# A change to a kernel

A Trainium2 kernel in raw Bass. Each change is traced through the code before it is run; then its result is given, and at the end why.

## The inputs

From the reference program:

~~~python
D_MODEL = 1024
BATCH = 1
SEQ = 256
DEPTH = 2
N_A_LAYERS = DEPTH // 2
N_B_LAYERS = DEPTH - N_A_LAYERS
CONV_WIDTH = 3
FFN_HIDDEN = -(-8 * D_MODEL // (3 * 256)) * 256
N_HEADS = 16
N_KV_GROUPS = 4
HEADS_PER_GROUP = N_HEADS // N_KV_GROUPS
HEAD_DIM = 64
L_CMP = 32
D_CMP = 16
L_SLC = 64
N_SEL = 16
WINDOW = 512
CMP_HIDDEN = 256
Q_BLOCK = 64
N_KV_SETS = 6
RMS_EPS = 1e-5
NEG_INF = -1e30
FORCE_BONUS = 1e4
DEPTH_2 = 1
ATTN_WIDTH = D_MODEL // 2
ATTN_HEAD_DIM = 64
N_ATTN_HEADS = ATTN_WIDTH // ATTN_HEAD_DIM
MLSTM_WIDTH = D_MODEL - ATTN_WIDTH
N_MLSTM_HEADS = 4
MLSTM_HEAD_DIM = MLSTM_WIDTH // N_MLSTM_HEADS
MLSTM_CHUNK = 64
CONV_WIDTH_2 = 4
DILATED_PATTERNS = ((128, 1), (512, 4), (2048, 16))
ATTN_BLOCK = 128
ATTN_SCALE = ATTN_HEAD_DIM ** -0.5
D_FF = ((8 * D_MODEL // 3 + 255) // 256) * 256
N_MOD = 6
RMS_EPS_2 = 1e-6
IN_COLS = sum(IN_SPLITS)
_drawn_inputs = setup_inputs
def setup_inputs(seed=0):
    out = dict(first_inputs(seed))
    for name, value in second_inputs(seed + 1).items():
        if name != "x":
            out[name + "_2"] = value
    return out
def setup_inputs(seed=0):
    import zlib
    import numpy as np
    out = dict(_drawn_inputs(seed))
    spreads = {}
    factors = {'kv_norm': 7.14,
     'cmp_pe_k': 8.0,
     'cmp_pe_v': 8.0,
     'b_norm': 8.0,
     'f_norm': 2.959,
     'g_mix_2': 4.337,
     'b_conv_2': 64.0,
     'b_igate_2': 200.0,
     'q_norm_g_2': 8.0,
     'k_norm_g_2': 8.0,
     'mlstm_norm_g_2': 19.65,
     'g_ffn_2': 4.078}
    for name, (base, spread) in spreads.items():
        noise = np.random.default_rng([zlib.crc32(name.encode()), seed]).standard_normal(out[name].shape)
        drawn = base * np.exp(spread * noise) if base else spread * noise
        out[name] = __import__('jax').numpy.asarray(drawn.astype(out[name].dtype))
    for name, factor in factors.items():
        out[name] = (out[name] * factor).astype(out[name].dtype)
    return out
~~~

## The kernel

This version passes the check below. Parts that the changes do not touch are left out, as marked.

~~~python
from contextlib import ExitStack
import concourse.bass as bass
from concourse import mybir
F32 = mybir.dt.float32
F32R = mybir.dt.float32r
ALU = mybir.AluOpType
ACT = mybir.ActivationFunctionType
AX_X = mybir.AxisListType.X
P = 128
T = 256
TT = T // P
D = 1024
KT = D // P
FFN = 2816
FT = FFN // P
# ... lines 16 to 40 left out
FFNS = (F0, F1, F2)
# ... lines 42 to 46 left out
def plan_chunks():
    chunks, chunk_of = [], {}
    def steps(first, n, pair):
        for g in range(first, first + n, 2):
# ... lines 51 to 67 left out
CHUNKS, CHUNK_OF = plan_chunks()
def layer_kernel(nc, t, out, last_stage=7):
# ... lines 70 to 72 left out
    def sem(name):
        return ctx.enter_context(nc.semaphore(name))
    g_raw = sb("g_raw", [P, 2, KT, 512])
    g_hi = sb("g_hi", [P, 2, KT, 256], F32R)
# ... lines 77 to 85 left out
    gu = sb("gu", [P, 2, 2, T])
# ... lines 87 to 175 left out
    vc_blk = sb("vc_blk", [P, NH, HD], on=over_b)
    hid_cmp = sb("hid_cmp", [P, 2, 2, NG, 16], on=over_b)
    kc_blk = sb("kc_blk", [P, NG, 2, 16], on=over_b)
    w2_k = sb("w2_k", [P, 2, 2, HD], on=over_b)
    w2_v = sb("w2_v", [P, 2, HD], on=over_b)
    over_b.close()
    over_b = ExitStack()
    dil_hi = sb("dil_hi", [P, 4, T], F32R, on=over_b)
    dil_lo = sb("dil_lo", [P, 4, T], F32R, on=over_b)
    e_dil = sb("e_dil", [P, 4, 384], on=over_b)
    pt_dil = sb("pt_dil", [P, 768], on=over_b)
    rows = sb("rows", [NM, 7, T], on=over_b)
    ones_row = sb("ones_row", [NM, T], on=over_b)
    decay = sb("decay", [P, NM, 384], on=over_b)
    l_emt = sb("l_emt", [P, T], on=over_b)
    l_den = sb("l_den", [P, T], on=over_b)
    l_root = sb("l_root", [P, T], on=over_b)
    l_sq = sb("l_sq", [P, NM, T], on=over_b)
    l_out = sb("l_out", [P, NM, T], on=over_b)
    mix = sb("mix", [P, NM, T], on=over_b)
    over_b.close()
    sb("over_b_extent", [P, 12288])
    ps = ctx.enter_context(nc.psum_tensor("ps", [P, 8, 512], F32))
    first_hi, first_lo = sem("first_hi"), sem("first_lo")
    x_loaded, par_loaded, side_loaded = [sem("x_loaded%d" % j) for j in range(4)], sem("par_loaded"), sem("side_loaded")
    second_loaded = [sem("second_loaded0"), sem("second_loaded1")]
    g_loaded, first_loaded = [sem("g_loaded0"), sem("g_loaded1")], [sem("first_loaded%d" % j) for j in range(4)]
    d_loaded = [sem("d_loaded0"), sem("d_loaded1")]
    ada_loaded = [sem("ada_loaded0"), sem("ada_loaded1")]
    w2_loaded, pad_made, kc_zeroed = sem("w2_loaded"), sem("pad_made"), sem("kc_zeroed")
    stored = sem("stored")
    consts = sem("consts")
    g_hi_made, g_lo_made = sem("g_hi_made"), sem("g_lo_made")
    d_hi_made, d_lo_made = sem("d_hi_made"), sem("d_lo_made")
    side_hi, side_lo = sem("side_hi"), sem("side_lo")
    g_done, g_evac = sem("g_done"), sem("g_evac")
    d_done, tail_done = sem("d_done"), sem("tail_done")
    opa_hi_made, opa_made = sem("opa_hi_made"), sem("opa_made")
    opb_hi_made, opb_made = sem("opb_hi_made"), sem("opb_made")
    ahead_hi_made, ahead_lo_made = sem("ahead_hi_made"), sem("ahead_lo_made")
    xin_hi_made, xin_made = sem("xin_hi_made"), sem("xin_made")
    csil_made = sem("csil_made")
    ada_turned = sem("ada_turned")
    fold_made, cmp_tok_copied, cmp_turned = sem("fold_made"), sem("cmp_tok_copied"), sem("cmp_turned")
    ada_added, ada_summed, mod_made = sem("ada_added"), sem("ada_summed"), sem("mod_made")
    res_added = sem("res_added")
    sq_made, ss_done, rms_made = sem("sq_made"), sem("ss_done"), sem("rms_made")
    y_made = sem("y_made")
    sq_added, ms_made = sem("sq_added"), sem("ms_made")
    c_copied = sem("c_copied")
    cross_copied, gu_summed = sem("cross_copied"), sem("gu_summed")
    gu_made, gate_scaled, k_copied, r_turned = sem("gu_made"), sem("gate_scaled"), sem("k_copied"), sem("r_turned")
    silu_made, hid_made, hid_hi_made, hid_lo_made = (sem("silu_made"), sem("hid_made"),
                                                     sem("hid_hi_made"), sem("hid_lo_made"))
    kv_copied = sem("kv_copied")
    b_cmp_made, cmp_hid_done, cmp_hid_silu = sem("b_cmp_made"), sem("cmp_hid_done"), sem("cmp_hid_silu")
    kc_done, kc_made = sem("kc_done"), sem("kc_made")
    gate_done, gate_exp, gate_turned, gates_copied = (sem("gate_done"), sem("gate_exp"), sem("gate_turned"),
                                                      sem("gates_copied"))
    cs_done, cs_shift, cs_exp, cs_made = sem("cs_done"), sem("cs_shift"), sem("cs_exp"), sem("cs_made")
    pct_done, pct_made = sem("pct_done"), sem("pct_made")
    bias_made = sem("bias_made")
    scored, shifted, exp_made, scaled = sem("scored"), sem("shifted"), sem("exp_made"), sem("scaled")
    pt_done, pt_copied, pv_done = sem("pt_done"), sem("pt_copied"), sem("pv_done")
    comb_done = sem("comb_done")
    act_evac, conv_tapped, conv_made = sem("act_evac"), sem("conv_tapped"), sem("conv_made")
    qk_sq, qk_ss, qk_root, qk_made = sem("qk_sq"), sem("qk_ss"), sem("qk_root"), sem("qk_made")
    if_done, if_in, if_abs = sem("if_done"), sem("if_in"), sem("if_abs")
    rows_made, a_turned, a_made = sem("rows_made"), sem("a_turned"), sem("a_made")
    emt_cast, arg_cast, arg_made, decay_made, emt_made = (sem("emt_cast"), sem("arg_cast"), sem("arg_made"),
                                                          sem("decay_made"), sem("emt_made"))
    ls_done, ls_made, num_done, lsq_made = sem("ls_done"), sem("ls_made"), sem("num_done"), sem("lsq_made")
    den_done, den_sq, lss_done, lms_made = sem("den_done"), sem("den_sq"), sem("lss_done"), sem("lms_made")
    lroot_made, lroot_cast, mix_made = sem("lroot_made"), sem("lroot_cast"), sem("mix_made")
    dve_own = sem("dve_own")
    conv_ready_made = sem("conv_ready_made")
    c_basic, c_block1 = 7, 7 + 23
    c_gain = c_block1 + 9
    c_comb, c_dil = c_gain + 3, c_gain + 3 + 6
    def halves(ap):
        return ap.rearrange("p k (two n) -> p k two n", two=2)
    def pair(bank, n=T):
        return ps[:, bank, 0:2 * n].rearrange("p (a n) -> p a n", a=2)
    def evacs(g):
        return g + 1 - FT * sum(g >= f + FT for f in FFNS) - max(0, min(MO - MX_ACT, g + 1 - MX_ACT))
    def gbank(g):
        return 6 if g in (QG + 2, QG + 3, WO) else 4 + g % 4
    def token_view(tile):
        return tile[:, :, :].rearrange("p k t -> p (k t)").rearrange("p (a d) -> p a d", a=TT)
    def w1_view(slot):
        return g_raw[:, slot, :, :].rearrange("p k n -> p (k n)").rearrange("p (l n) -> p l n", l=16)
    def par_col(name, i=0, n=1):
        return par[:, ROWS[name] + i:ROWS[name] + i + n]
    def raw_step(g):
        c = CHUNK_OF[g]
        return raw_cols(c % 2, g % 2, CHUNKS[c][0] == "pair")
    def raw_cols(slot, half, paired):
        if paired:
            return halves(g_raw[:, slot, :, :])[:, :, :, half * P:(half + 1) * P]
        return g_raw[:, slot, :, half * 256:(half + 1) * 256]
    def part_view(parts, g, paired):
# ... lines 277 to 280 left out
    r_next = gu[:, 0, 0, :]
    r_sq = gu[:, 0, 1, :]
    pct = gu[:, 0, :, :]
    gate_row = gu[0:48, 0, 0, :]
    vrep = gu[:, 1, :, :]
    mod_rows = (e_odd[:, 1, :], gu[:, :, :, :].rearrange("p a b t -> p (a b t)")[:, 0:768])
# ... lines 287 to 297 left out
    def gate_and_up(g):
        return ps[:, 4 + 2 * (g % 2):6 + 2 * (g % 2), :]
    HI_COLS, LO_COLS, BOTH_COLS = slice(0, T), slice(T, 2 * T), slice(0, 2 * T)
    def kv_tiles(s):
        return gu[:, s % 4 // 2 if s >= 2 else s, :, :]
# ... lines 303 to 332 left out
    def weight_of(g):
# ... lines 334 to 336 left out
        for first, n, w in ((BG, 4, t["a_w_in"][0]), (AO, 4, t["a_w_out"][0]), (KV, 6, t["w_kv"]),
                            (QG, 4, t["b_w_qg"][0]), (WO, 4, t["b_w_o"][0]),
                            (MX, 14, t["w_in_2"][0]), (MO, 4, t["w_out_2"][0])):
            if first <= g < first + n:
                return w, None, 256 * (g - first), None
# ... lines 342 to 353 left out
    def _(sp):
# ... lines 355 to 383 left out
        def load_ffn(f):
            c0, g0, d0, dc0 = CHUNK_OF[FFNS[f]], FFNS[f], FT * f, FT // 2 * f
            for c in range(3):
                load_g(c0 + c)
                if c == 0 and f > 0:
                    sp.wait_ge(g_done, (WO if f == 1 else MO) + 1)
# ... lines 390 to 394 left out
            with sp.Fori(0, 4) as i:
                for r in range(2):
                    sp.wait_ge(g_hi_made, i * 4 + (g0 + 4 + 2 * r))
                    sp.wait_ge(g_lo_made, i * 4 + (g0 + 4 + 2 * r))
                    load_pair((c0 + 3 + r) % 2, wa, wb, i * 512 + 256 * (3 + r), i * 512 + 256 * (3 + r))
                    sp.wait_ge(d_hi_made, i * 4 + (d0 + 4 + 2 * r))
                    sp.wait_ge(d_lo_made, i * 4 + (d0 + 4 + 2 * r))
# ... lines 402 to 445 left out
    def _(pool):
# ... lines 447 to 461 left out
        def load_ada(first, last):
            for m in range(first, last):
# ... lines 464 to 480 left out
        const(pool.tensor_scalar(cd, cd, 15.5, None, ALU.add))
# ... lines 482 to 505 left out
        pool.tensor_tensor(fold, ident[:, 0:64], ident[:, 64:128], ALU.add).then_inc(fold_made, 1)
# ... lines 507 to 514 left out
        if last_stage >= 5:
# ... lines 516 to 518 left out
            const(pool.tensor_scalar(gain_sq[:, :, :], gain_sq[:, :, :], 1e-6, None, ALU.add))
# ... lines 520 to 532 left out
            const(pool.tensor_tensor(dil_count[:, :], dil_count[:, :], dil_mask[:, :], ALU.add))
# ... lines 534 to 540 left out
    def _(act):
        def split_g(g):
# ... lines 543 to 546 left out
            if g >= 2:
                act.wait_ge(g_done, g - 1)
            paired = CHUNKS[c][0] == "pair"
            act.activation(part_view(g_hi, g, paired), raw_step(g), ACT.Copy).then_inc(g_hi_made, 1)
        def split_ahead(g, buf):
            c = CHUNK_OF[g]
            act.wait_ge(g_loaded[c % 2], 32 * (c // 2 + 1))
            act.activation(buf[:, :, :], raw_step(g)[:, 0:4, :], ACT.Copy).then_inc(ahead_hi_made, 1)
        def split_rest(g):
            paired = CHUNKS[CHUNK_OF[g]][0] == "pair"
            act.wait_ge(g_done, g - 1)
            act.activation(part_view(g_hi, g, paired)[:, 4:8], raw_step(g)[:, 4:8], ACT.Copy).then_inc(g_hi_made, 1)
        def gained_hi(n, j, buf, signal, gain, first=0):
            piece_ready(act, n, j)
            for k in (2 * j, 2 * j + 1):
                act.activation(buf[:, k, :], xres[:, k, :], ACT.Identity, scale=par_col(gain, first + k)).then_inc(signal, 1)
        def squares(n, j):
            piece_ready(act, n, j)
            act.activation(ybuf[:, 2 * j:2 * j + 2, :], xres[:, 2 * j:2 * j + 2, :], ACT.Square).then_inc(sq_made, 1)
        def root(n):
            act.wait_ge(ss_done, n + 1)
            e = 1 if n == 6 else 0
            act.activation(rstd[:, :], ps[:, 0, 0:T], ACT.Sqrt, scale=1.0 / D, bias=eps[:, e:e + 1]).then_inc(rms_made, 1)
        def product_and_gained(first, n, buf, signal, gain, gain_first):
            for s in range(4):
                if s < 3:
                    act.wait_ge(g_done, first + s + 1)
                    split_g(first + s + 2)
                if s >= 1:
                    gained_hi(n, s - 1, buf, signal, gain, gain_first)
                    squares(n, s - 1)
            gained_hi(n, 3, buf, signal, gain, gain_first)
            split_g(first + 5)
            squares(n, 3)
        def hi_of_y(fills):
            for buf, signal, y0, bias in fills:
                for k in range(KT):
                    act.wait_ge(y_made, y0 + k + 1)
                    if bias is None:
                        act.activation(buf[:, k, :], ybuf[:, k, :], ACT.Copy).then_inc(signal, 1)
                    else:
                        act.activation(buf[:, k, :], ybuf[:, k, :], ACT.Identity, bias=mod_col(bias + k)).then_inc(signal, 1)
        def split_d(dslot, slot, loaded, free, j):
            act.wait_ge(d_loaded[slot], loaded)
            if free is not None:
                act.wait_ge(d_done, free)
            act.activation(d_hi[:, dslot, :], d_raw[:, slot, j, :], ACT.Copy).then_inc(d_hi_made, 1)
        def ffn(f):
            g0, d0, c0, dc0 = FFNS[f], FT * f, CHUNK_OF[FFNS[f]], FT // 2 * f
            def step(i, r, tail=False, first=False, ahead=False):
                s4 = i * 4
                g = gu[:, r % 2, 0, :]
                def silu():
                    act.wait_ge(gu_made, s4 + (d0 + r + 1))
                    if f < 2:
                        act.activation(g, g, ACT.Silu).then_inc(silu_made, 1)
                    else:
                        act.activation(g, g, ACT.Silu, bias=shift_cols(r % 2)[:, 0:1]).then_inc(silu_made, 1)
                if f < 2:
                    act.wait_ge(g_done, s4 + (g0 + r + 1))
                    if not first or d0 + r >= 2:
                        act.wait_ge(hid_lo_made, s4 + (d0 + r - 1))
                    act.activation(gu[:, r % 2, :, :], gate_and_up(r)[:, :, T:2 * T], ACT.Copy).then_inc(cross_copied, 1)
                else:
                    silu()
                if not tail and not ahead:
                    c = c0 + (r + 2) // 2
                    act.wait_ge(g_loaded[c % 2], i * 32 + 32 * (c // 2 + 1))
                    act.wait_ge(g_done, s4 + (g0 + r + 1))
                    act.activation(part_view(g_hi, g0 + r, True), raw_cols(c % 2, r % 2, True),
                                   ACT.Copy).then_inc(g_hi_made, 1)
                if f < 2:
                    silu()
                act.wait_ge(hid_made, s4 + (d0 + r + 1))
                if not first or d0 + r >= 2:
                    act.wait_ge(d_done, s4 + (d0 + r - 1))
                act.activation(hid_hi[:, r % 2, :], gu[:, r % 2, 1, :], ACT.Copy).then_inc(hid_hi_made, 1)
                c = dc0 + r // 2
                if not ahead or f == 2:
                    free = None if first and d0 + r < 2 else s4 + (d0 + r - 1)
                    split_d(r % 2, c % 2, i * 16 + 16 * (c // 2 + 1), free, r % 2)
                if tail:
                    split_g(g0 + 20 + r + 2)
            split_g(g0 + 2)
            if f < 2:
                for r in range(2):
                    c = dc0 + r // 2
                    split_d(r % 2, c % 2, 16 * (c // 2 + 1), None if d0 + r < 2 else d0 + r - 1, r % 2)
            root((1, 3, 6)[f])
            if f == 2:
                act.activation(small[:, 12:14], eps[:, 0:2], ACT.Silu)
            split_g(g0 + 3)
            for r in range(4):
                step(0, r, first=True, ahead=r < 2)
            with act.Fori(1, 5) as i:
                for r in range(4):
                    step(i, r)
            for r in range(2):
                step(5, r, tail=True)
        act.dma_start(par[:, :], t["params"]).then_inc(par_loaded, 16)
        for j in range(4):
            act.dma_start(xres[:, 2 * j:2 * j + 2, :], t["x"][:, 2 * j:2 * j + 2, :]).then_inc(x_loaded[j], 16)
        act.wait_ge(consts, c_basic)
        act.activation(small[:, 12:14], eps[:, 0:2], ACT.Sqrt)
        act.wait_ge(par_loaded, 16)
        for q in range(4):
            ks = slice(2 * q, 2 * q + 2)
            gained_hi(0, q, opa_hi, opa_hi_made, "a_norm")
            act.wait_ge(first_loaded[q], 32)
            for s in range(2):
                act.activation(part_view(g_hi, s, True)[:, ks], raw_step(s)[:, ks],
                               ACT.Copy).then_inc(first_hi if q < 3 else g_hi_made, 1)
        for j in range(4):
            squares(0, j)
        for h in range(2):
            ks = slice(4 * h, 4 * h + 4)
            act.wait_ge(second_loaded[h], 32)
            if h == 0:
                act.wait_ge(g_done, CV + 1)
            act.activation(part_view(g_hi, 2, True)[:, ks], raw_step(2)[:, ks],
                           ACT.Copy).then_inc(g_hi_made if h else first_hi, 1)
        split_g(CV + 3)
        root(0)
        for i in range(8):
            act.wait_ge(g_done, CV + i + 1)
            if i >= 2:
                act.wait_ge(g_evac, i - 1)
            act.activation(gu[:, i % 2, 0, :], ps[:, gbank(CV + i), 0:T], ACT.Copy).then_inc(c_copied, 1)
# ... lines 675 to 678 left out
        act.activation(qg_hi[:, :, :], qg_raw[:, :, :], ACT.Copy).then_inc(side_hi, 1)
        act.activation(if_hi[:, :, 0:NM], if_raw[:, :, 0:NM], ACT.Copy)
        act.activation(if_hi[:, :, 32:36], if_raw[:, :, NM:2 * NM], ACT.Copy).then_inc(side_hi, 1)
        for s in range(4):
            split_g(BG + s + 2)
            act.wait_ge(g_evac, BG + s + 1)
            act.activation(opb_hi[:, 2 * s:2 * s + 2, :], ybuf[:, 2 * s:2 * s + 2, :], ACT.Copy).then_inc(opb_hi_made, 1)
# ... lines 686 to 688 left out
        if last_stage >= 3:
# ... lines 690 to 698 left out
            def pad_copies(s):
# ... lines 700 to 703 left out
                act.activation(x[0:HD, :, 0, 0:T], tiles[0:HD], ACT.Copy)
                act.activation(x[HD:P, :, 0, 0:T - 1], tiles[0:HD, :, 1:T], ACT.Copy).then_inc(kv_copied, 1)
            def key_copies(s):
# ... lines 707 to 709 left out
                act.activation(k[0:HD, :, 0, :], tiles[0:HD], ACT.Copy)
                act.activation(k[HD:P, :, 0, :], tiles[0:HD], ACT.Copy).then_inc(kv_copied, 1)
# ... lines 712 to 717 left out
            def tokens_copy(w):
                act.wait_ge(cmp_hid_done, w + 1)
                act.activation(hid_tok(w), ps[:, w, 0:256], ACT.Copy).then_inc(cmp_tok_copied, 1)
# ... lines 721 to 751 left out
            def compressed_copy(q):
                act.wait_ge(pct_done, q + 1)
                act.activation(pct[:, q, :], ps[:, 6 if q else 7, 0:T], ACT.Copy).then_inc(pct_made, 1)
            for j in range(1, NH // 2 + 2):
# ... lines 756 to 759 left out
                if j >= 2:
                    act.wait_ge(pv_done, 2 * j - 2)
                    act.activation(opa_hi[:, j - 2, :], ps[:, 7, 0:T], ACT.Copy).then_inc(opa_hi_made, 1)
                if 1 <= j < NH // 2 + 1:
                    for q in range(3):
# ... lines 765 to 767 left out
                        act.activation(pt_buf[:, 512 * q:512 * q + 512], ps[:, 4 + q % 2, :], ACT.Copy).then_inc(pt_copied, 1)
# ... lines 769 to 783 left out
        if last_stage >= 5:
# ... lines 785 to 792 left out
            def evac_values(s):
                act.wait_ge(g_done, MX + s + 1)
                n = s // 2 % 2
                v = v_a if s < 8 else v_m
                act.activation(v[:, :, n * T:(n + 1) * T], pair(gbank(MX + s)), ACT.Copy).then_inc(act_evac, 1)
            def evac_conv(s):
                n = (s - 5) // 2
                act.wait_ge(g_done, MX + s + 1)
                if n >= 1:
                    act.wait_ge(conv_made, n)
                act.activation(zpad[:, :, 4:T + 4], pair(gbank(MX + s)), ACT.Copy).then_inc(act_evac, 1)
# ... lines 804 to 809 left out
            def evac_gate(s):
                act.wait_ge(g_done, MX + s + 1)
# ... lines 812 to 834 left out
            def dil_copies(p):
# ... lines 836 to 838 left out
                act.activation(pt_dil[:, 0:512], ps[:, 2, :], ACT.Copy).then_inc(pt_copied, 1)
                act.wait_ge(pt_done, PT_NSA + 2 * p + 2)
                act.activation(pt_dil[:, 512:768], ps[:, 3, 0:T], ACT.Copy).then_inc(pt_copied, 1)
            def dil_out(p):
                act.wait_ge(pv_done, NH + 2 * p + 2)
                act.activation(dil_hi[:, p, :], ps[:, 3, T:2 * T], ACT.Copy).then_inc(opa_hi_made, 1)
# ... lines 845 to 915 left out
        if last_stage >= 6:
# ... lines 917 to 937 left out
            for m in range(NM):
                act.wait_ge(mix_made, m + 1)
                act.activation(opa_hi[:, 4 + m, :], mix[:, m, :], ACT.Copy).then_inc(opa_hi_made, 1)
            act.wait_ge(lss_done, 4)
            for g in (F2, F2 + 1):
                c = CHUNK_OF[g]
                act.wait_ge(g_loaded[c % 2], 32 * (c // 2 + 1))
                act.activation(part_view(g_hi, g, True)[:, 0:4], raw_step(g)[:, 0:4], ACT.Copy).then_inc(ahead_hi_made, 1)
            act.wait_ge(mod_made, 2)
            for s in range(5):
                if s < 4:
                    act.wait_ge(g_done, MO + s + 1)
                if s < 3:
                    split_rest(MO + s + 2)
                if s == 0:
                    act.activation(xin_hi[:, :, T:T + 2], mod[:, 24:32].unsqueeze(2).to_broadcast([P, KT, 2]), ACT.Copy)
# ... lines 954 to 969 left out
    def _(dve):
# ... lines 971 to 975 left out
        def split_g(g):
# ... lines 977 to 980 left out
            dve.tensor_tensor(part_view(g_lo, g, paired), raw_step(g), part_view(g_hi, g, paired).bitcast(F32),
# ... lines 982 to 986 left out
        def split_rest(g):
            paired = CHUNKS[CHUNK_OF[g]][0] == "pair"
            dve.wait_ge(g_hi_made, g + 1)
            dve.tensor_tensor(part_view(g_lo, g, paired)[:, 4:8], raw_step(g)[:, 4:8],
                              part_view(g_hi, g, paired)[:, 4:8].bitcast(F32), ALU.subtract).then_inc(g_lo_made, 1)
        def add_squares(n, pieces=(1, 2, 3)):
            for j in pieces:
                dve.wait_ge(sq_made, 4 * norm_index(n) + j + 1)
                ins = dve.tensor_tensor(ybuf[:, 0:2, :], ybuf[:, 0:2, :], ybuf[:, 2 * j:2 * j + 2, :], ALU.add)
                if j < 3 or n < 4:
                    own(ins)
                if j == 3:
                    if n < 4:
                        ins = dve.tensor_tensor(ybuf[:, 0, :], ybuf[:, 0, :], ybuf[:, 1, :], ALU.add)
                    ins.then_inc(sq_added, 1)
        def norm_parts(scale, fills):
            for hi, lo, hi_signal, hi0, lo_signal, gain, bias in fills:
# ... lines 1004 to 1008 left out
                for k in range(KT):
# ... lines 1010 to 1013 left out
                    else:
                        ins = dve.scalar_tensor_tensor(out=lo[:, k, :], in0=ybuf[:, k, :], scalar=mod_col(bias + k),
                                                       in1=h, op0=ALU.add, op1=ALU.subtract)
                    ins.then_inc(lo_signal, 1)
        def gained_lo(j, hi, lo, hi_signal, hi0, lo_signal, gain, first=0):
            for k in (2 * j, 2 * j + 1):
                dve.wait_ge(hi_signal, hi0 + k + 1)
                dve.scalar_tensor_tensor(out=lo[:, k, :], in0=xres[:, k, :], scalar=par_col(gain, first + k),
                                         in1=hi[:, k, :].bitcast(F32), op0=ALU.mult,
                                         op1=ALU.subtract).then_inc(lo_signal, 1)
        def invert_rms(n):
            dve.wait_ge(rms_made, n + 1)
            own(dve.reciprocal(rstd[:, :], rstd[:, :]))
        def fill_a(fill, gain, bias=None):
            return (opa_hi, opa_lo, opa_hi_made, 8 * A_FILL[fill], opa_made, gain, bias)
        def split_d(dslot, slot, n, j):
            dve.wait_ge(d_hi_made, n)
            dve.tensor_tensor(d_lo[:, dslot, :], d_raw[:, slot, j, :], d_hi[:, dslot, :].bitcast(F32),
                              ALU.subtract).then_inc(d_lo_made, 1)
        def ada_pair(f, i, q, parts=(0, 1)):
            m0 = 24 * f + q
            acc = ada_acc[:, bass.ds(i * 512 + 3072 * f, 512)]
            for half in parts:
                if half == 0:
                    dve.wait_ge(ada_loaded[q % 2], i * 32 + 16 * (m0 // 2 + 1))
                k, raw = 2 * q + half, ada_raw[:, q % 2, half, :]
                if k == 0:
                    ins = dve.tensor_scalar(acc, raw, csil[:, 0:1], None, ALU.mult)
                else:
                    dve.wait_ge(ada_added, i * 8 + 48 * f + k)
                    ins = dve.scalar_tensor_tensor(out=acc, in0=raw, scalar=csil[:, k:k + 1], in1=acc,
                                                   op0=ALU.mult, op1=ALU.add)
                ins.then_inc(ada_added, 1)
        def make_mod(half):
            n, rows32 = 24 * half, mod_rows[half]
            dve.wait_ge(ada_summed, half + 1)
            for b in (2, 3):
                ins = dve.transpose(rows32[:, 384 * (b - 2):384 * (b - 1)], ps[:, b, 0:384])
            ins.then_inc(ada_turned, 1)
            dve.wait_ge(ada_turned, half + 1)
            sums = rows32.rearrange("p (c m) -> p c m", m=32)[:, :, 0]
            own(dve.tensor_tensor(mod[:, n:n + 24], sums, par_col("b_ada_2", n, 24), ALU.add))
            dve.scalar_tensor_tensor(out=gmod[:, 8 * half:8 * half + 8], in0=mod[:, n + 8:n + 16], scalar=1.0,
                                     in1=par_col("g_ffn_2" if half else "g_mix_2", 0, 8),
                                     op0=ALU.add, op1=ALU.mult).then_inc(mod_made, 1)
        def ffn(f, norm, follow=None):
            g0, d0, c0, dc0 = FFNS[f], FT * f, CHUNK_OF[FFNS[f]], FT // 2 * f
            def step(i, r, tail=False, ahead=False):
                s4 = i * 4
                g, u = gu[:, r % 2, 0, :], gu[:, r % 2, 1, :]
                dve.wait_ge(g_done, s4 + (g0 + r + 1))
                if f == 2:
                    dve.tensor_copy(shift_cols(r % 2).unsqueeze(2), gate_and_up(r)[:, :, T:T + 1])
                product = gate_and_up(r)[:, :, 0:T]
                if f < 2:
                    dve.wait_ge(cross_copied, s4 + (d0 + r + 1))
                    dve.tensor_tensor(gu[:, r % 2, :, :], product, gu[:, r % 2, :, :], ALU.add).then_inc(gu_summed, 1)
                    dve.wait_ge(gu_summed, s4 + (d0 + r + 1))
                    product = gu[:, r % 2, :, :]
                dve.tensor_tensor(gu[:, r % 2, :, :], product,
                                  rstd[:, :].unsqueeze(1).to_broadcast([P, 2, T]), ALU.mult).then_inc(gu_made, 1)
                with_ada = f < 2 and not tail and not ahead
                if with_ada:
                    ada_pair(f, i, r, (0,))
                dve.wait_ge(gu_made, s4 + (d0 + r + 1))
                dve.wait_ge(silu_made, s4 + (d0 + r + 1))
                if f < 2:
                    dve.tensor_tensor(u, g, u, ALU.mult).then_inc(hid_made, 1)
                else:
                    dve.scalar_tensor_tensor(out=u, in0=u, scalar=shift_cols(r % 2)[:, 1:2], in1=g,
                                             op0=ALU.add, op1=ALU.mult).then_inc(hid_made, 1)
                if not tail and not ahead:
                    c = c0 + (r + 2) // 2
                    dve.wait_ge(g_hi_made, s4 + (g0 + r + 3))
                    dve.tensor_tensor(part_view(g_lo, g0 + r, True), raw_cols(c % 2, r % 2, True),
                                      part_view(g_hi, g0 + r, True).bitcast(F32), ALU.subtract).then_inc(g_lo_made, 1)
                if with_ada:
                    ada_pair(f, i, r, (1,))
                dve.wait_ge(hid_hi_made, s4 + (d0 + r + 1))
                dve.tensor_tensor(hid_lo[:, r % 2, :], u, hid_hi[:, r % 2, :].bitcast(F32),
                                  ALU.subtract).then_inc(hid_lo_made, 1)
                c = dc0 + r // 2
                if not ahead or f == 2:
                    split_d(r % 2, c % 2, s4 + (d0 + r + 1), r % 2)
                elif r == 0:
                    split_d(1, c % 2, d0 + 2, 1)
                if tail and r == 0:
                    split_g(g0 + 22)
                elif ahead and r == 0:
                    split_g(g0 + 3)
            split_g(g0 + 2)
            if f < 2:
                split_d(0, dc0 % 2, d0 + 1, 0)
            invert_rms(norm)
            for r in range(4):
                step(0, r, ahead=r < 2)
            if f == 1:
                dve.wait_ge(mod_made, 1)
                own(dve.tensor_tensor(gmod[:, 0:8], gmod[:, 0:8], par_col("final_norm", 0, 8), ALU.mult))
                own(dve.tensor_scalar(q_gain, par_col("q_norm_g_2"), HD ** -0.5, None, ALU.mult))
            with dve.Fori(1, 5) as i:
                for r in range(4):
                    step(i, r)
            for r in range(2):
                step(5, r, tail=True)
            for k in range(KT if f == 2 else 0):
                if k < 6:
                    dve.wait_ge(tail_done, 6 + k // 2 + 1)
                else:
                    dve.wait_ge(d_done, d0 + FT)
                dve.scalar_tensor_tensor(out=xres[:, k, :], in0=pair(k // 2)[:, k % 2, :], scalar=mod_col(40 + k),
                                         in1=xres[:, k, :], op0=ALU.mult, op1=ALU.add).then_inc(res_added, 1)
            for j in range(4 if f < 2 else 0):
                if j < 3:
                    dve.wait_ge(tail_done, 3 * f + j + 1)
                else:
                    dve.wait_ge(d_done, d0 + FT)
                x = xres[:, 2 * j:2 * j + 2, :]
                dve.tensor_tensor(x, pair(j), x, ALU.add).then_inc(res_added, 1)
# ... lines 1133 to 1140 left out
        for q in range(4):
# ... lines 1142 to 1144 left out
            for s in range(2):
# ... lines 1146 to 1149 left out
                dve.tensor_tensor(part_view(g_lo, s, True)[:, ks], raw_step(s)[:, ks],
                                  part_view(g_hi, s, True)[:, ks].bitcast(F32),
# ... lines 1152 to 1157 left out
        for i in range(8):
# ... lines 1159 to 1161 left out
            evac(dve.tensor_tensor(z[:, 4:T + 4], ps[:, gbank(g), T:2 * T], gu[:, i % 2, 0, :], ALU.mult), g)
            own(dve.tensor_tensor(z[:, 4:T + 4], z[:, 4:T + 4], r_sq, ALU.mult))
            own(dve.tensor_scalar(u, z[:, 2:T + 2], par_col("a_conv", i), None, ALU.mult))
            for w in (1, 2):
                own(dve.scalar_tensor_tensor(out=u, in0=z[:, 2 + w:T + 2 + w], scalar=par_col("a_conv", 8 * w + i),
                                             in1=u, op0=ALU.mult, op1=ALU.add))
# ... lines 1168 to 1177 left out
        for s in range(4):
            y = ybuf[:, 2 * s:2 * s + 2, :]
            own(dve.tensor_tensor(y, y, rstd[:, :].unsqueeze(1).to_broadcast([P, 2, T]), ALU.mult))
            dve.wait_ge(g_done, BG + s + 1)
# ... lines 1182 to 1188 left out
        def add_product(first, *operand):
            hi, lo, hi_signal, hi0, lo_signal, gain, gain_first = operand
            for s in range(4):
                if s == 3:
                    gained_lo(2, hi, lo, hi_signal, hi0, lo_signal, gain, gain_first)
                dve.wait_ge(g_done, first + s + 1)
                x = xres[:, 2 * s:2 * s + 2, :]
                evac(dve.tensor_tensor(x, pair(gbank(first + s)), x, ALU.add), first + s)
                if s < 3:
                    split_g(first + s + 2)
                if s in (1, 2):
                    gained_lo(s - 1, hi, lo, hi_signal, hi0, lo_signal, gain, gain_first)
                    if first == AO:
                        dve.wait_ge(csil_made, 1)
                    ada_pair(0 if first == AO else 1, 0, s - 1)
            gained_lo(3, hi, lo, hi_signal, hi0, lo_signal, gain, gain_first)
            split_g(first + 5)
            add_squares(1 if first == AO else 3)
# ... lines 1207 to 1211 left out
        if last_stage >= 3:
# ... lines 1213 to 1222 left out
            def cmp_blocks(w):
                pe = par_col("cmp_pe_v" if w else "cmp_pe_k", 0, 16)
                for q in range(2):
                    x = x_cmp[:, w, :, 16 * q:16 * q + 256].rearrange("p g (n l two) -> p l g n two", l=8, two=2)
                    e = pe[:, 8 * q:8 * q + 8].unsqueeze(2).unsqueeze(3).to_broadcast([P, 8, NG, 16])
                    dve.tensor_tensor(b_cmp[:, 8 * q:8 * q + 8, :, :], x[:, :, :, :, 0], e, ALU.add).then_inc(b_cmp_made, 1)
            for s in range(6):
                g = KV + s
                dve.wait_ge(g_done, g + 1)
# ... lines 1232 to 1271 left out
            def evac_q(s):
                g = QG + s
                dve.wait_ge(g_done, g + 1)
# ... lines 1275 to 1281 left out
            own(dve.tensor_scalar(gates[:, :, :], gates[:, :, :], 1.0, None, ALU.add))
# ... lines 1283 to 1303 left out
            def shift(h):
                dve.wait_ge(scored, h + 1)
                dve.wait_ge(bias_made, h + 1)
                for a, b, lo, w in SOFTMAX:
# ... lines 1308 to 1310 left out
                    last = dve.tensor_tensor_reduce(e_of(h)[:, lo:lo + w], src, bias, -1.0, 3.0e38,
                                                    ALU.add, ALU.min, nmax[:, h // 2 % 2, i:i + 1])
                last.then_inc(shifted, 1)
            def compressed_shift(q):
                x = c_half(q)
                dve.wait_ge(cs_done, q + 1)
                own(dve.tensor_tensor(x.rearrange("p (a h n) -> p a h n", a=TT, n=16),
                                      ps[:, 6 if q else 4, 0:T].rearrange("p (a h n) -> p a h n", a=TT, n=16),
                                      cmp_bias[:, :, NH2 * q:NH2 * q + NH2, :], ALU.add))
# ... lines 1320 to 1322 left out
            def compressed_factors(q):
                x = c_half(q)
                dve.wait_ge(cs_exp, q + 1)
                own(dve.tensor_reduce(c_max(q), c4(x), AX_X, ALU.add))
# ... lines 1327 to 1367 left out
        if last_stage >= 5:
            total = gu[:, 1, :, :]
            for j in range(1, 4):
                dve.wait_ge(sq_made, 4 * 4 + j + 1)
                ins = dve.tensor_tensor(total, ybuf[:, 0:2, :] if j == 1 else total, ybuf[:, 2 * j:2 * j + 2, :], ALU.add)
# ... lines 1373 to 1382 left out
            def evac_heads(s):
                g, b = MX + s, MX_COLS[s]
                dve.wait_ge(g_done, g + 1)
# ... lines 1386 to 1399 left out
            def gate_rows():
# ... lines 1401 to 1404 left out
                own(dve.tensor_tensor_scan(rows[:, 2, :], ones_row[:, :], rows[:, 1, :], 0.0, ALU.mult, ALU.add))
# ... lines 1406 to 1408 left out
                dve.tensor_tensor(rows[:, 6, :], rows[:, 2, :], rows[:, 4, :], ALU.add).then_inc(rows_made, 1)
            def dil_shift(p):
                dve.wait_ge(consts, c_dil)
                for e in range(2):
                    dve.wait_ge(scored, NH + 2 * p + e + 1)
                    for a, lo, w in ((1, 0, 256), (0, 256, 128)):
                        last = dve.tensor_tensor_reduce(e_dil[:, 2 * (p % 2) + e, lo:lo + w], ps[:, e, lo:lo + w],
                                                        dil_mask[:, lo:lo + w], -1.0, 3.0e38, ALU.add, ALU.min,
                                                        nmax[:, p % 2, 2 * e + a:2 * e + a + 1])
                    last.then_inc(shifted, 1)
            def dil_normalize(p):
                for e in range(2):
                    dve.wait_ge(exp_made, NH + 2 * p + e + 1)
                    for a, lo, w in ((1, 0, 256), (0, 256, 128)):
                        x = e_dil[:, 2 * (p % 2) + e, lo:lo + w]
                        last = dve.tensor_tensor_reduce(x, x, dil_count[:, lo:lo + w], 1.0, 0.0, ALU.mult, ALU.add,
# ... lines 1425 to 1436 left out
            def conv(n):
                for w in (1, 2, 3):
                    for a in range(2):
# ... lines 1440 to 1444 left out
                        ins = dve.scalar_tensor_tensor(out=qk_m[:, i, :], in0=zpad[:, a, 1 + w:T + 1 + w],
                                                       scalar=par_col("w_conv_2", 8 * w + i), in1=qk_m[:, i, :],
                                                       op0=ALU.mult, op1=ALU.add)
# ... lines 1448 to 1451 left out
            def decay_args(heads):
                for m in heads:
                    dve.wait_ge(arg_cast, max(2, m + 1))
                    x = ps[:, 3, m * T:(m + 1) * T] if m < 2 else ps[:, m - 2, 0:T]
                    dve.tensor_tensor(decay[:, m, 0:256], x, lstm_mask[:, 0:256], ALU.add)
                    dve.tensor_tensor(decay[:, m, 256:384], x[:, P:T], lstm_mask[:, 256:384],
                                      ALU.add).then_inc(arg_made, 1)
# ... lines 1459 to 1468 left out
            for i in range(2):
                dve.tensor_scalar(rows[:, i, :], ps[32 * i:32 * i + NM, 2, 0:T], if_bias[32 * i:32 * i + NM, :], None,
                                  ALU.add).then_inc(if_in, 1)
# ... lines 1472 to 1516 left out
        if last_stage >= 6:
# ... lines 1518 to 1538 left out
            dve.scalar_tensor_tensor(out=l_root[:, :], in0=l_den[:, :], scalar=1e-6 * P, in1=ps[:, gbank(MO + 3), 0:T],
                                     op0=ALU.mult, op1=ALU.add).then_inc(lms_made, 1)
# ... lines 1541 to 1551 left out
            for i, g in ((3, F2), (4, F2 + 1)):
                dve.wait_ge(ahead_hi_made, i)
                dve.tensor_tensor(part_view(g_lo, g, True)[:, 0:4], raw_step(g)[:, 0:4],
                                  part_view(g_hi, g, True)[:, 0:4].bitcast(F32), ALU.subtract)
            for s in range(5):
                if s < 3:
                    split_rest(MO + s + 2)
                if s < 4:
                    dve.wait_ge(g_done, MO + s + 1)
                    for a in range(2):
                        k = 2 * s + a
                        ins = dve.scalar_tensor_tensor(out=xres[:, k, :], in0=pair(gbank(MO + s))[:, a, :],
                                                       scalar=mod_col(16 + k), in1=xres[:, k, :],
                                                       op0=ALU.mult, op1=ALU.add)
# ... lines 1566 to 1582 left out
    def _(pe):
        def g_step(g, hi, lo, ready, tokens_out=False, waited=False, ks=range(KT), first_half=None, ahead=None,
# ... lines 1585 to 1589 left out
                if not late_lo:
                    pe.wait_ge(g_lo_made, g + 1)
                if g >= 4:
                    g_free(g - 4)
            passes = ((0, 2), (1,)) if hi_ready else ((0, 1), (2,)) if late_lo else ((0, 1, 2),)
            for i, products in enumerate(passes):
                if late_lo and i == 1:
                    pe.wait_ge(g_lo_made, g + 1)
                for k in ks:
                    if hi_ready and i == 0:
                        hi_ready(k)
                    elif hi_ready or i == 0:
                        ready(k)
                    if first_half is not None:
                        hi, lo = first_half if k < 4 else (opa_hi, opa_lo)
                    w_hi, w_lo = (w[:, k, :] for w in ahead) if ahead else (w[:, slot, k, :] for w in (g_hi, g_lo))
                    sides = ((w_hi, hi), (w_hi, lo), (w_lo, hi))
                    for a in range(2):
                        for n in products:
                            wt, xt = sides[n][0], sides[n][1][:, k, :]
                            st = dict(start=(k == 0 and n == 0 and (a == 0 or g >= F2)),
                                      stop=(k == KT - 1 and n == passes[-1][-1]), skip_group_check=True)
                            if g >= F2:
                                mm = pe.matmul(gate_and_up(g)[:, a, 0:T + 2], wt[:, a * P:(a + 1) * P], xt, **st)
                            elif tokens_out:
                                mm = pe.matmul(pair(b)[:, a, :], xt[:, a * P:(a + 1) * P], wt, **st)
                            else:
                                mm = pe.matmul(pair(b)[:, a, :], wt[:, a * P:(a + 1) * P], xt, **st)
            if ks[-1] == KT - 1:
                mm.then_inc(g_done, 1)
        def product(g, parts, x, k, cols, start=False):
            for a in range(2):
                mm = pe.matmul(gate_and_up(g)[:, a, cols], parts[:, g % 2, k, a * P:(a + 1) * P], x[:, k, cols],
                               start=start, stop=(k == KT - 1), skip_group_check=True)
            return mm
        def opening_step(g, x, hi_ready, ready):
            pe.wait_ge(g_hi_made, g + 1)
            pe.wait_ge(g_lo_made, g + 1)
            pe.wait_ge(g_evac, evacs(g - 3))
            for k in range(KT):
                hi_ready(k)
                product(g, g_hi, x, k, HI_COLS, start=(k == 0))
                product(g, g_lo, x, k, HI_COLS)
            for k in range(KT):
                ready(k)
                mm = product(g, g_hi, x, k, LO_COLS)
            mm.then_inc(g_done, 1)
        def wide_step(g, x, n):
            pe.wait_ge(g_hi_made, n)
            pe.wait_ge(g_lo_made, n)
            for k in range(KT):
                product(g, g_hi, x, k, BOTH_COLS, start=(k == 0))
                mm = product(g, g_lo, x, k, HI_COLS)
            mm.then_inc(g_done, 1)
        def g_free(g):
            for f, first in enumerate(FFNS):
                if first <= g < first + FT:
                    pe.wait_ge(gu_summed, FT * (f + 1))
                    return
            if MX_ACT <= g < MO:
                pe.wait_ge(act_evac, g - MX_ACT + 1)
                return
            pe.wait_ge(g_evac, evacs(g))
        def no_wait(k):
            pass
        def filled(signal, before, per=1):
            return lambda k: pe.wait_ge(signal, before + k // per + 1)
        def a_filled(fill):
            return filled(opa_made, 8 * A_FILL[fill])
        def a_hi_filled(fill):
            return filled(opa_hi_made, 8 * A_FILL[fill])
        def sum_squares(n):
            pe.wait_ge(sq_added, norm_index(n) + 1)
            parts = 1 if n < 4 else 2
            for k in range(parts):
                mm = pe.matmul(ps[:, 0, 0:T], ones[:, :], ybuf[:, k, :], start=(k == 0), stop=(k == parts - 1))
            mm.then_inc(ss_done, 1)
        def ada_rows(half):
            pe.wait_ge(ada_added, 48 * (half + 1))
            acc = ada_acc[:, 3 * D * half:3 * D * (half + 1)].rearrange("p (c q i) -> p c q i", q=4, i=32)
            for b in (2, 3):
                for q in range(4):
                    mm = pe.matmul(ps[32 * q:32 * q + 32, b, 0:384].rearrange("p (c i) -> p c i", i=32), ones[:, 0:32],
                                   acc[:, 12 * (b - 2):12 * (b - 1), q, :], start=True, stop=True)
            mm.then_inc(ada_summed, 1)
        def unread(n):
            for i in range(n):
                pe.matmul(ps[:, 3, 0:P], ones[:, :], ones[:, :], start=True, stop=True)
        def both_squares():
            pe.wait_ge(consts, c_gain)
            for j in range(4):
                pe.wait_ge(sq_made, 4 * 4 + j + 1)
                for k in (2 * j, 2 * j + 1):
                    mm = pe.matmul(ps[:, 0, 0:T], gain_sq[:, k, :], ybuf[:, k, :], start=(k == 0), stop=(k == KT - 1))
            mm.then_inc(ss_done, 1)
            pe.wait_ge(sq_added, 5)
            for k in range(2):
                mm = pe.matmul(ps[:, 4, 0:T], ones[:, :], gu[:, 1, k, :], start=(k == 0), stop=(k == 1))
            mm.then_inc(ss_done, 1)
        def ffn(f, norm, x, ready, hi_ready):
            g0, d0 = FFNS[f], FT * f
            if f == 2:
                g_step(g0, xin_hi, xin_lo, ready, hi_ready=hi_ready)
                sum_squares(norm)
                g_step(g0 + 1, xin_hi, xin_lo, no_wait, late_lo=True)
            else:
                opening_step(g0, x, hi_ready, ready)
                pe.wait_ge(g_evac, evacs(g0 - 1))
                wide_step(g0 + 1, x, g0 + 2)
                sum_squares(norm)
            def d_step(i, r, s):
                pe.wait_ge(d_hi_made, i * 4 + (d0 + r + 1))
                pe.wait_ge(d_lo_made, i * 4 + (d0 + r + 1))
                pe.wait_ge(hid_lo_made, i * 4 + (d0 + r + 1))
# ... lines 1704 to 1711 left out
            def both(i, r, s):
                if f == 2:
                    pe.wait_ge(g_hi_made, i * 4 + (g0 + r + 3))
                    pe.wait_ge(g_lo_made, i * 4 + (g0 + r + 3))
                    pe.wait_ge(gu_made, i * 4 + (d0 + r + 1))
                    g_step(g0 + r + 2, xin_hi, xin_lo, no_wait, waited=True)
                else:
                    pe.wait_ge(gu_summed, i * 4 + (d0 + r + 1))
                    wide_step(g0 + r + 2, x, i * 4 + (g0 + r + 3))
# ... lines 1721 to 1763 left out
        if last_stage >= 3:
# ... lines 1765 to 1846 left out
            def query_units(first, n):
                for u in range(first, first + n):
# ... lines 1849 to 1854 left out
            def out_units(s, first, n):
                for k in range(first, first + n):
# ... lines 1857 to 2169 left out
~~~

## The check

Each version is built for the chip and then run in the instruction-level simulator with its race detector on. The run must end, and the outputs must be finite and agree with the reference within bounds. A version can fail by a data race, a semaphore race, a deadlock, NaN or inf, wrong values, a read of memory that it has not written, or a refusal by the build. The simulator fills memory that was never written with NaN and refuses most reads of bytes that still belong to an earlier tile.

## Change 1, to the kernel above

~~~diff
--- before.py
+++ after.py
@@ -223,7 +223,7 @@
     y_made = sem("y_made")
     sq_added, ms_made = sem("sq_added"), sem("ms_made")
     c_copied = sem("c_copied")
-    cross_copied, gu_summed = sem("cross_copied"), sem("gu_summed")
+    gu_summed = sem("gu_summed")
     gu_made, gate_scaled, k_copied, r_turned = sem("gu_made"), sem("gate_scaled"), sem("k_copied"), sem("r_turned")
     silu_made, hid_made, hid_hi_made, hid_lo_made = (sem("silu_made"), sem("hid_made"),
                                                      sem("hid_hi_made"), sem("hid_lo_made"))
@@ -602,12 +602,7 @@
                         act.activation(g, g, ACT.Silu).then_inc(silu_made, 1)
                     else:
                         act.activation(g, g, ACT.Silu, bias=shift_cols(r % 2)[:, 0:1]).then_inc(silu_made, 1)
-                if f < 2:
-                    act.wait_ge(g_done, s4 + (g0 + r + 1))
-                    if not first or d0 + r >= 2:
-                        act.wait_ge(hid_lo_made, s4 + (d0 + r - 1))
-                    act.activation(gu[:, r % 2, :, :], gate_and_up(r)[:, :, T:2 * T], ACT.Copy).then_inc(cross_copied, 1)
-                else:
+                if f == 2:
                     silu()
                 if not tail and not ahead:
                     c = c0 + (r + 2) // 2
@@ -1066,8 +1061,8 @@
                     dve.tensor_copy(shift_cols(r % 2).unsqueeze(2), gate_and_up(r)[:, :, T:T + 1])
                 product = gate_and_up(r)[:, :, 0:T]
                 if f < 2:
-                    dve.wait_ge(cross_copied, s4 + (d0 + r + 1))
-                    dve.tensor_tensor(gu[:, r % 2, :, :], product, gu[:, r % 2, :, :], ALU.add).then_inc(gu_summed, 1)
+                    cross = gate_and_up(r)[:, :, T:2 * T]
+                    dve.tensor_tensor(gu[:, r % 2, :, :], product, cross, ALU.add).then_inc(gu_summed, 1)
                     dve.wait_ge(gu_summed, s4 + (d0 + r + 1))
                     product = gu[:, r % 2, :, :]
                 dve.tensor_tensor(gu[:, r % 2, :, :], product,
~~~

### Trace

**Step 1. The diff, hunk by hunk.**
- Hunk 1 removes the semaphore `cross_copied`. `gu_summed` stays.
- Hunk 2, ScalarE, `ffn.step`: for `f < 2` it removes the wait on `g_done`, the wait on `hid_lo_made`, and the copy of `gate_and_up(r)[:, :, T:2 * T]` into `gu[:, r % 2, :, :]`. For `f == 2`, `silu()` is still called first.
- Hunk 3, VectorE, `ffn.step`: it removes the wait on `cross_copied`. The sum now reads `product` (columns 0:256) and `cross` (columns 256:512) of `gate_and_up(r)` and writes `gu[:, r % 2, :, :]`.

**Step 2. The name that goes.** Do any printed lines still use `cross_copied`? The increment sat in the removed ScalarE block and the wait in the removed VectorE line. No other printed line names it. Left-out ranges cannot be searched, but the printed lines show one producer and one consumer, both gone. No wait is left without its increment.

**Step 3. Shapes and banks of the new sum.** `gate_and_up(g)` is `ps[:, 4 + 2 * (g % 2):6 + 2 * (g % 2), :]`. For r = 0 these are banks 4 and 5, for r = 1 banks 6 and 7. `product` is [128, 2, 256] and `cross` is [128, 2, 256]. The output `gu[:, r % 2, :, :]` is [128, 2, 256] fp32 in SBUF. The shapes match, and every access is in bounds of a 512-column bank.

**Step 4. Who has written columns 256:512?** For `f < 2`, `opening_step` writes `HI_COLS` with `start=(k == 0)` and later `LO_COLS` with `start=False`. The `start` clears the bits of the bank, so the first write to the low columns overwrites. `wide_step` writes `BOTH_COLS`. Both end with `mm.then_inc(g_done, 1)` on the last matmul, and matmuls complete in order. VectorE still waits `g_done >= s4 + (g0 + r + 1)`: i = 0, r = 0 gives g0 + 1; i = 1, r = 2 gives g0 + 7; i = 5, r = 1 gives g0 + 22. Both halves are complete before the read, so no unwritten bytes are read.

**Step 5. When PE reuses the banks.** `both` waits `gu_summed >= i * 4 + (d0 + r + 1)` before `wide_step(g0 + r + 2, ...)`, which has the same parity and so the same two banks. At i = 0, r = 0 this is d0 + 1, reached when the sum completes. The sum is now the only reader of both column ranges for `f < 2`, so `gu_summed` covers all reads. One PSUM reader is removed, and no ScalarE access to those banks remains beside the VectorE one.

**Step 6. Overwriting `gu` without the `hid_lo_made` wait.** Could the new VectorE write run over a reader of slot r % 2 from step r - 2? Among the readers were:
- ScalarE's silu, before `silu_made`, on which VectorE waits.
- ScalarE's `hid_hi` copy of `gu[:, r % 2, 1, :]`, before `hid_hi_made`. VectorE waits on it at `dve.wait_ge(hid_hi_made, s4 + (d0 + r + 1))`.
- VectorE's own `hid_lo` subtraction, earlier in the same queue. VectorE's own waits on `gu_summed` and `gu_made` in the step between come behind that read and cover it.

For r = 2 the write follows all of step 0, including that step's wait on `hid_hi_made`. VectorE's earlier writes, the product with `rstd` and the `u` product, are covered by its `gu_made` wait and by the chain `hid_made`, ScalarE, `hid_hi_made`. No order is lost here.

**Step 7. The first steps of each ffn.** For f = 0, `gu` last held `r_sq` and the C copies. The C copies feed VectorE products. For f = 1, `gu` held `pct` and similar views, whose PE reads come before the products counted by `g_done` in PE order. Some of these consumers are left out, so this order is only plausible from printed lines, but no printed line contradicts it.

**Step 8. ScalarE without its `g_done` wait.** The split of the next weights keeps `act.wait_ge(g_done, s4 + (g0 + r + 1))`. `silu()` waits `gu_made`, which follows the sum. At r = 0, ahead, ScalarE goes straight to `gu_made >= d0 + 1`; VectorE reaches it with `g_done` alone. No cycle arises: the sum needs only PE. In later steps ScalarE's split needs `g_done` and the loaded chunk, and VectorE's sum no longer needs ScalarE. The chain is shorter than before.

**Step 9. RAW after the sum.** VectorE waits `gu_summed >= s4 + (d0 + r + 1)` before multiplying `gu` by `rstd`. That line is kept, so the multiply sees the finished sum.

**Step 10. Operand legality of the new sum.** The instruction is `dve.tensor_tensor(gu[:, r % 2, :, :], product, cross, ALU.add)`. `product` and `cross` are both slices of `ps`, allocated by `nc.psum_tensor`. The PSUM page of the Trainium skill says a VectorE instruction may take at most one tensor input from PSUM, and that with two the chip reads the second as zeros without an error. The exceptions are pointer scalars and two match pairs; `tensor_tensor` is neither. Before the change the second input was `gu`, in SBUF. Other printed VectorE sums with a PSUM input, `pair(j)` with `x`, or `ps[:, gbank(g), T:2 * T]` with `gu`, also pair it with SBUF. For `f == 2` the inputs are one PSUM view and `rstd`.

**Step 11. What the illegal operand leads to.** The instruction is traced on the first `step(0, 0)` of ffn 0, at build time, so a check of operands meets it before any execution. If nothing refuses it and zeros are read, the cross term, high weights times low activations, is missing from gate and up. That would lose only the activations' rounding correction, a small relative error per value. If the simulator reads both correctly, the arithmetic is the same sum as before.

**Step 12. Weighing.** Semaphores, banks, written bits and slot reuse hold on the printed lines. The one fault is certain on every schedule: two PSUM tensor inputs in one VectorE instruction. The rule is a plain hardware operand rule, visible statically, so a refusal at the build is expected first. Wrong values are the second possibility, and a silent pass the third. The forecast is a refusal.

Verdict before the run: the build refuses it (chance of passing: 13 in 100).

### Result

The version was refused by the build.

~~~text
AssertionError: tensor_tensor: in0 and in1 cannot both be in PSUM; an instruction reads at most one non-scalar input from PSUM (copy one to SBUF first)
  line 964, in layer_kernel: @block.vector
  line 1206, in _: ffn(0, 1, follow=kv_lo if last_stage >= 3 else None)
  line 1104, in ffn: step(0, r, ahead=r < 2)
  line 1065, in step: dve.tensor_tensor(gu[:, r % 2, :, :], product, cross, ALU.add).then_inc(gu_summed, 1)
~~~

## Trying a fix

Step 10 found it: in0 is product and in1 is cross, both slices of ps. Lines 1104 and 1065 of the message are step(0, 0) and its sum in ffn(0, 1). VectorE must move cross into gu first, with a counted wait before the sum.

~~~diff
--- before.py
+++ after.py
@@ -224,5 +224,5 @@
     sq_added, ms_made = sem("sq_added"), sem("ms_made")
     c_copied = sem("c_copied")
-    gu_summed = sem("gu_summed")
+    cross_copied, gu_summed = sem("cross_copied"), sem("gu_summed")
     gu_made, gate_scaled, k_copied, r_turned = sem("gu_made"), sem("gate_scaled"), sem("k_copied"), sem("r_turned")
     silu_made, hid_made, hid_hi_made, hid_lo_made = (sem("silu_made"), sem("hid_made"),
@@ -1063,5 +1063,7 @@
                 if f < 2:
                     cross = gate_and_up(r)[:, :, T:2 * T]
-                    dve.tensor_tensor(gu[:, r % 2, :, :], product, cross, ALU.add).then_inc(gu_summed, 1)
+                    dve.tensor_copy(gu[:, r % 2, :, :], cross).then_inc(cross_copied, 1)
+                    dve.wait_ge(cross_copied, s4 + (d0 + r + 1))
+                    dve.tensor_tensor(gu[:, r % 2, :, :], product, gu[:, r % 2, :, :], ALU.add).then_inc(gu_summed, 1)
                     dve.wait_ge(gu_summed, s4 + (d0 + r + 1))
                     product = gu[:, r % 2, :, :]
~~~

The copy and the sum each read one PSUM tensor, and ScalarE stays out of the evacuation. One cross_copied increment per step matches s4 + (d0 + r + 1), with d0 = 22 for f = 1. The sum follows the copy, so gu_summed still frees both bank halves. The f == 2 path already writes gu without a hid_lo_made wait. Left-out users of gu before the first steps remain a small risk. Chance of passing: 88 in 100.

The patched version passed the check.

The pass confirms that the split pair of instructions builds and gives right values without ScalarE's two removed waits; the patched version was not run on a chip. The patch cures the fault for the check. It gives up the direct sum: `cross_copied`, a wait and a copy return, the copy now on VectorE. "VectorE must move cross into gu first" is too strong: ScalarE's copy would also do, or `product` could be the operand moved.

## Why change 1 failed

The deciding rule is that a VectorE instruction takes at most one tensor input from PSUM. It is stated by the builder and by the PSUM page of the Trainium skill. Before the change, ScalarE's copy put the cross columns in `gu`, in SBUF, and VectorE waited for `cross_copied`, so the sum had one input on each side. No schedule or semaphore value enters into the refusal.

On a chip. The build refuses this version, so no program exists and nothing reaches a chip.

The trace in hindsight. The forecast was right: step 10 decided it, and step 11 placed the refusal at the first `step` of ffn 0. Step 10 has one false word: it lists "`ps[:, gbank(g), T:2 * T]` with `gu`" among VectorE "sums", but that line uses `ALU.mult`. Its point stands, because one input there is in SBUF.

Step 7 rested on left-out consumers of `gu`, and step 2 could not search the left-out lines for `cross_copied`. The patched version declares that name again, so its pass does not test step 2. It does run without ScalarE's waits on `g_done` and `hid_lo_made` before the `gu` write, which bears out steps 6 to 8 for the check. In it the sum is no longer the only reader of the banks, as step 5 had it, but the copy comes before the sum, so `gu_summed` still covers both reads. The wrong-values alternative of steps 11 and 12 was not run.

To carry over. When a change removes a copy from PSUM to SBUF and feeds its source straight to a VectorE instruction, trace every tensor input of that instruction to its allocation and count those in PSUM; outside the two match pairs, more than one is refused. The output and pointer scalars do not count.
